# A change to a kernel

A Trainium2 kernel in Tile for eight cores. Each change is traced through the code before it is run; then its result is given, and at the end why.

## The inputs

From the reference program:

~~~python
D_MODEL = 2048
BATCH = 1
SEQ = 1024
DEPTH = 1
CTX_LEN = 256
GRID_W = 64
MIX_WIDTH = D_MODEL
POOL_WIDTH = MIX_WIDTH // 2
SSM_WIDTH = MIX_WIDTH - POOL_WIDTH
POOL_WINDOWS = (2, 4, 8, 16)
POOL_GROUPS = len(POOL_WINDOWS)
POOL_GROUP_W = POOL_WIDTH // POOL_GROUPS
SSM_GROUP_CH = 16
SSM_GROUPS = SSM_WIDTH // SSM_GROUP_CH
SSM_STATE = 64
DT_MIN = 1e-3
DT_MAX = 1e-1
EPS = 1e-6
kernel_name = "hybrid_pool_s5_prefix_dit_block"
_drawn_inputs = setup_float32
def setup_float32(seed: int = 0) -> dict:
    key = jax.random.key(0)
    k = jax.random.split(key, 24)
    nrm = jax.random.normal
    D, G, N, H = D_MODEL, SSM_GROUPS, SSM_STATE, SSM_GROUP_CH
    n_idx = jnp.arange(N, dtype=jnp.float32)
    return {
        "x": nrm(k[0], (BATCH, SEQ, D), jnp.float32),
        "c": nrm(k[1], (BATCH, D), jnp.float32),
        "ctx": nrm(k[2], (BATCH, CTX_LEN, D), jnp.float32),
        "c_ctx": nrm(k[3], (D,), jnp.float32),
        "ada_w": nrm(k[4], (DEPTH, D, 3 * D), jnp.float32) * (0.5 * D ** -0.5),
        "ada_b": 0.01 * nrm(k[5], (DEPTH, 3 * D), jnp.float32),
        "norm_g": 1.0 + 0.01 * nrm(k[6], (DEPTH, D), jnp.float32),
        "in_w": nrm(k[7], (DEPTH, D, 2 * MIX_WIDTH), jnp.float32) * D ** -0.5,
        "pool_w": nrm(k[8], (DEPTH, POOL_GROUPS, POOL_GROUP_W, POOL_GROUP_W), jnp.float32) * POOL_GROUP_W ** -0.5,
        "pool_scale": 1.0 + 0.1 * nrm(k[9], (DEPTH, POOL_WIDTH), jnp.float32),
        "s5_lam_re": -0.5 + 0.01 * nrm(k[10], (DEPTH, 2, G, N), jnp.float32),
        "s5_lam_im": jnp.pi * n_idx + 0.01 * nrm(k[11], (DEPTH, 2, G, N), jnp.float32),
        "s5_log_dt": jax.random.uniform(k[12], (DEPTH, 2, G), jnp.float32,
                                        minval=math.log(DT_MIN), maxval=math.log(DT_MAX)),
        "s5_b_re": nrm(k[13], (DEPTH, 2, G, N, H), jnp.float32) * (2 * H) ** -0.5,
        "s5_b_im": nrm(k[14], (DEPTH, 2, G, N, H), jnp.float32) * (2 * H) ** -0.5,
        "s5_c_re": nrm(k[15], (DEPTH, 2, G, H, N), jnp.float32) * N ** -0.5,
        "s5_c_im": nrm(k[16], (DEPTH, 2, G, H, N), jnp.float32) * N ** -0.5,
        "s5_d": nrm(k[17], (DEPTH, SSM_WIDTH), jnp.float32),
        "glu_w": nrm(k[18], (DEPTH, SSM_WIDTH, 2 * SSM_WIDTH), jnp.float32) * SSM_WIDTH ** -0.5,
        "glu_b": 0.01 * nrm(k[19], (DEPTH, 2 * SSM_WIDTH), jnp.float32),
        "out_w": nrm(k[20], (DEPTH, MIX_WIDTH, D), jnp.float32) * MIX_WIDTH ** -0.5,
        "final_g": 1.0 + 0.01 * nrm(k[21], (D,), jnp.float32),
    }
def setup_float32(seed=0):
    import zlib
    import numpy as np
    out = dict(_drawn_inputs(seed))
    spreads = {}
    factors = {'ctx': 64.0,
     'c_ctx': 64.0,
     'ada_b': 8.0,
     'norm_g': 31.402,
     'pool_scale': 4.068,
     's5_lam_re': 64.0,
     's5_lam_im': 54.392,
     's5_log_dt': 64.0,
     's5_b_re': 64.0,
     's5_b_im': 64.0,
     's5_c_re': 64.0,
     's5_c_im': 64.0,
     'glu_b': 64.0,
     'final_g': 29.898}
    for name, (base, spread) in spreads.items():
        noise = np.random.default_rng([zlib.crc32(name.encode()), seed]).standard_normal(out[name].shape)
        drawn = base * np.exp(spread * noise) if base else spread * noise
        out[name] = __import__('jax').numpy.asarray(drawn.astype(out[name].dtype))
    for name, factor in factors.items():
        out[name] = (out[name] * factor).astype(out[name].dtype)
    return out
def setup_inputs():
    return {k: jnp.asarray(v).astype(jnp.bfloat16) for k, v in setup_float32(0).items()}
~~~

## The kernel

This version passes the check below. Parts that the changes do not touch are left out, as marked.

~~~python
import math
import ml_dtypes
import numpy as np
import concourse.bass as bass
import concourse.tile as tile
from concourse import mybir
from concourse.replica_groups import get_dma_mask_from_physical, logical_to_physical_core_id, CoreAddress
BF = mybir.dt.bfloat16
F32 = mybir.dt.float32
ACT = mybir.ActivationFunctionType
OP = mybir.AluOpType
GROUPS = [list(range(8))]
EPS = 1e-6
MAGIC = 12582912.0
TWO_PI = 6.2831845
def input_shard_spec():
    A = ("core_a", "core_b", "hbm")
    return {
        "x": (None, A, None),
        "ctx": (None, A, None),
# ... lines 21 to 54 left out
            return np.clip(t + h, 0, n) - np.clip(t - h, 0, n)
        cc = (cnt(16)[:, None] * cnt(64)[None, :]).reshape(128, 8)
        small[core, :, 0:8] = -cc
        small[core, :, 8:24] = 1.0 / cnt(16)
        small[core, :, 24:88] = 1.0 / cnt(64)
    return strip.reshape(8, 128, 1136), small
SHARE = {
    "adaS": "A0", "adaG": "A0", "bpa0": "A0", "adaH": "A1", "bpa1": "A1",
    "w_ps": "W0", "bsaP0": "W0", "w_zz": "W1", "bsaP1": "W1",
# ... lines 64 to 70 stand in the diff
ENG = mybir.EngineType
def kernel(tc, ins, outs):
    with tc.manual_schedule(engines={ENG.PE, ENG.Pool, ENG.SP, ENG.DVE, ENG.Activation}):
        _body(tc, ins, outs)
def _body(tc, ins, outs):
    nc = tc.nc
    V, S, G, PE, SY = nc.vector, nc.scalar, nc.gpsimd, nc.tensor, nc.sync
    half = np.arange(128) < 64
    k8 = np.arange(8)
# ... lines 80 to 83 left out
    iota_d = nc.inline_tensor(np.tile(np.arange(160), (128, 1)).astype(np.float32), "iota_c")
# ... lines 85 to 88 left out
    with tc.sbuf_pool(name="sb", bufs=1) as sb, tc.psum_pool(name="ps", bufs=8) as pp:
        def T(shape, dt, name, tag=None):
            return sb.tile(shape, dt, name=name, tag=tag or SHARE.get(name, name))
        def edge(inst, dep, kind):
            tc.add_manual_dep(inst.ins, dep.ins.name, mybir.DependencyInfo(kind, mybir.DependencyReason.DATA), reason="issue order")
            return inst
        def after(inst, dep):
            return edge(inst, dep, mybir.DependencyClass.Sync)
        def bank(name, dt=F32):
            return pp.tile([128, 512 if dt == F32 else 1024], dt, name=name, tag="bank")
        xr = T([128, 2048], BF, "xr")
        cr = T([32, 2048], BF, "cr")
        cv = T([128, 2, 2], BF, "cv")
        etab = T([128, 18], F32, "etab")
        iota = T([128, 160], F32, "iota")
        ident = T([128, 128], BF, "ident")
# ... lines 105 to 109 left out
        w_ps = T([128, 16, 2, 128], BF, "w_ps")
# ... lines 111 to 117 left out
        one = T([128, 1], F32, "one")
        hpi = T([128, 1], F32, "hpi")
        warm = T([128, 1], F32, "warm")
        Qxt = T([128, 2, 8, 15, 16], BF, "Qx")
        Qx = [Qxt[:, 0], Qxt[:, 1]]
        xaf = [T([128, 4128], BF, f"xa{j}") for j in range(4)]
        xa = [t[:, 0:4096].rearrange("p (r f) -> p r f", r=8) for t in xaf]
        aw = ins["ada_w"][0].rearrange("(k p) c -> p k c", p=128)
        iw = ins["in_w"][0].rearrange("(k p) c -> p k c", p=128)
        S.dma_start(out=cv[:, :, 0], in_=ins["c"][0].rearrange("(k p) -> p k", p=128))
        S.dma_start(out=cv[:, :, 1], in_=ins["c_ctx"][:].rearrange("(k p) -> p k", p=128))
        SY.dma_start(out=xr[:], in_=ins["x"][0])
        G.memset(one[:], 1.0)
        G.memset(rowsA[:], 0.0)
        SY.dma_start(out=ident[:], in_=ident_d[:])
        SY.dma_start(out=rowsA[0:8, :].rearrange("g (d n) -> g d n", d=2), in_=ins["s5_lam_re"][0].rearrange("d g n -> g d n"))
        SY.dma_start(out=rowsA[8:16, :].rearrange("g (d n) -> g d n", d=2), in_=ins["s5_lam_im"][0].rearrange("d g n -> g d n"))
        SY.dma_start(out=ldt[:], in_=ins["s5_log_dt"][0].rearrange("d g -> g d"))
        SY.dma_start(out=adaS[:], in_=aw[:, :, 2048:4096])
        SY.dma_start(out=etab[:], in_=table_d[:])
        SY.dma_start(out=adaH[:], in_=aw[:, :, 0:2048])
        SY.dma_start(out=rowsB[0:16, :], in_=ins["norm_g"][0].rearrange("(j p) -> j p", p=128))
        SY.dma_start(out=rowsB[16:48, :], in_=ins["ada_b"][0, 0:4096].rearrange("(j p) -> j p", p=128))
        pid = SY.partition_id()
        G.memset(ones[:], 1.0)
        for t in xaf:
            G.memset(t[:, 4096:4128], 0.0)
        S.activation(out=warm[:], in_=one[:], func=ACT.Sqrt)
        V.memset(hpi[:], math.pi / 2)
# ... lines 147 to 151 left out
        def inv_rms(ss, n, name):
            rin = T([128, 1], F32, name + "_rin")
            V.tensor_scalar(out=rin[0:n, :], in0=ss[0:n, :], scalar1=1.0 / 2048, scalar2=EPS, op0=OP.mult, op1=OP.add)
# ... lines 155 to 157 left out
        V.tensor_copy(out=rowsA[32:40, :].rearrange("g (d n) -> g d n", d=2), in_=ldt[:].unsqueeze(2).broadcast_to([8, 2, 64]))
        b = bank("colp", BF)
        PE.transpose(b[:, 0:40], rowsA[:], ident[0:40, 0:40])
        cols = T([128, 40], F32, "cols")
        V.tensor_copy(out=cols[:], in_=b[:, 0:40])
# ... lines 163 to 167 left out
        S.activation(out=th[:], in_=cvf, func=ACT.Tanh, scale=0.5)
        lre, lim, ldc = cols[:, 0:8], cols[:, 8:16], cols[:, 32:40]
        dt = T([128, 8], F32, "dt")
        S.activation(out=dt[:], in_=ldc, func=ACT.Exp)
        for h in range(4):
            V.tensor_scalar(out=xn[:, 512 * h:512 * h + 512], in0=xr[:, 512 * h:512 * h + 512], scalar1=rin[:], scalar2=None, op0=OP.mult)
        xt = [T([128, 16, 4, 8], BF, f"xt{j}") for j in range(4)]
        ct = T([128, 16, 32], BF, "ct")
        ca = T([128, 8, 16, 32], BF, "ca")
        xtp = []
        for j in range(4):
            b = bank(f"xtp{j}", BF)
            for q in range(4):
                PE.transpose(b[:, 128 * q:128 * q + 128], xn[:, 128 * (4 * j + q):128 * (4 * j + q) + 128], ident[:])
            xtp.append(b)
        def xt_copy(e, j):
            return e(out=xt[j][:].rearrange("p c k e -> p k c e"), in_=xtp[j][:, 0:512].rearrange("p (k c e) -> p k c e", k=4, c=16))
        xt_copy(S.copy, 0)
        V.tensor_scalar(out=th[:], in0=th[:], scalar1=1.0, scalar2=0.5, op0=OP.add, op1=OP.mult)
        sc = T([128, 2, 2], BF, "sc")
        V.tensor_tensor(out=sc[:].rearrange("p a b -> p (a b)"), in0=th[:], in1=cvf, op=OP.mult)
        ar = T([128, 8], F32, "ar")
        rho = T([128, 8], F32, "rho")
        V.tensor_tensor(out=ar[:], in0=lre, in1=dt[:], op=OP.mult)
        V.tensor_tensor(out=rho[:], in0=lim, in1=dt[:], op=OP.mult)
        ang = T([128, 8, 18], F32, "ang")
        mag = T([128, 8, 18], F32, "mag")
        tmpa = T([128, 8, 18], F32, "tmpa")
        tmp8 = T([128, 8], F32, "tmp8")
        eb = etab[:].unsqueeze(1).broadcast_to([128, 8, 18])
        V.tensor_tensor(out=mag[:], in0=ar[:].unsqueeze(2).broadcast_to([128, 8, 18]), in1=eb, op=OP.mult)
        V.tensor_scalar(out=rho[:], in0=rho[:], scalar1=1.0 / (2.0 * math.pi), scalar2=None, op0=OP.mult)
        def frac(eng, out, in_, tmp):
            eng.tensor_scalar(out=tmp, in0=in_, scalar1=MAGIC, scalar2=MAGIC, op0=OP.add, op1=OP.subtract)
            eng.tensor_tensor(out=out, in0=in_, in1=tmp, op=OP.subtract)
        S.activation(out=mag[:], in_=mag[:], func=ACT.Exp)
        frac(V, rho[:], rho[:], tmp8[:])
        V.tensor_tensor(out=ang[:], in0=rho[:].unsqueeze(2).broadcast_to([128, 8, 18]), in1=eb, op=OP.mult)
        frac(V, ang[:], ang[:], tmpa[:])
        absa = T([128, 8, 18], F32, "absa")
        V.scalar_tensor_tensor(out=absa[:], in0=ang[:], scalar=0.25, in1=ang[:], op0=OP.is_gt, op1=OP.subtract)
        shp = T([128, 64], F32, "shp")
        def ada(src, i):
            b = bank(f"ada{i}")
            first = None
            for j in range(16):
                for k in range(2):
                    m = PE.matmul(b[:, 2 * j:2 * j + 2], src[:, k, 128 * j:128 * j + 128], sc[:, k], start=k == 0, stop=k == 1)
                    first = first or m
            return b, first
        def load_ps(j, dep):
            ks = slice(4 * j, 4 * j + 4)
            for w in range(2):
                d = SY.dma_start(out=w_ps[:, ks, w], in_=iw[:, ks, bass.ds(pid * 128 + 1024 * w, 128)])
                if w == 0 and dep is not None:
                    after(d, dep)
# ... lines 224 to 247 stand in the diff
        den = T([128, 8], F32, "den")
        t0 = T([128, 8], F32, "t0")
        t1 = T([128, 8], F32, "t1")
        t2 = T([128, 8], F32, "t2")
        fr = T([128, 8], F32, "fr")
        fi = T([128, 8], F32, "fi")
        V.tensor_tensor(out=den[:], in0=lre, in1=lre, op=OP.mult)
        V.tensor_tensor(out=t0[:], in0=lim, in1=lim, op=OP.mult)
        V.tensor_tensor(out=den[:], in0=den[:], in1=t0[:], op=OP.add)
        V.reciprocal(out=den[:], in_=den[:])
        V.tensor_scalar(out=t0[:], in0=Are[:, :, 16], scalar1=-1.0, scalar2=None, op0=OP.add)
        V.tensor_tensor(out=t1[:], in0=t0[:], in1=lre, op=OP.mult)
        V.tensor_tensor(out=t2[:], in0=Aim[:, :, 16], in1=lim, op=OP.mult)
        V.tensor_tensor(out=t1[:], in0=t1[:], in1=t2[:], op=OP.add)
        V.tensor_tensor(out=fr[:], in0=t1[:], in1=den[:], op=OP.mult)
        V.tensor_tensor(out=t1[:], in0=Aim[:, :, 16], in1=lre, op=OP.mult)
        V.tensor_tensor(out=t2[:], in0=t0[:], in1=lim, op=OP.mult)
        V.tensor_tensor(out=t1[:], in0=t1[:], in1=t2[:], op=OP.subtract)
        V.tensor_tensor(out=fi[:], in0=t1[:], in1=den[:], op=OP.mult)
        s3 = [128, 8, 16]
        bbr = T(s3, F32, "bbr")
        bbi = T(s3, F32, "bbi")
        u0 = T(s3, F32, "u0")
        b = bank("colb", BF)
        PE.transpose(b[:, 0:48], rowsB[:], ident[0:48, 0:48])
        colb = T([128, 48], F32, "colb")
        V.tensor_copy(out=colb[:], in_=b[:, 0:48])
        Cr = T([128, 8, 16], BF, "Cr")
        Ci = T([128, 8, 16], BF, "Ci")
        nCi = T([128, 8, 16], BF, "nCi")
        mod = T([128, 2, 16, 2], F32, "mod")
        rt = T([128, 8, 160], F32, "rt")
        rtu = T([128, 8, 160], F32, "rtu")
        CT = T([128, 8, 160], BF, "CT")
        ST = T([128, 8, 160], BF, "ST")
        DD = T([128, 8, 8, 16], BF, "DD")
        R8 = T([128, 8, 160], F32, "R8")
        s4 = [128, 8, 8, 16]
        eQr, eQi, ePr, ePi = Are[:, :, 0:8], Aim[:, :, 0:8], Are[:, :, 8:16], Aim[:, :, 8:16]
        m0 = T(s4, F32, "m0")
        m1 = T(s4, F32, "m1")
        m0p = T(s4, F32, "m0p")
        m1p = T(s4, F32, "m1p")
        Qc = [T(s4, BF, "Qcr"), T(s4, BF, "Qci")]
        Pm = [T(s4, BF, "Pr"), T(s4, BF, "Pni")]
        def outer(e, ta, tb, out, A0, B0, A1, B1, op):
            def ex(a):
                return a.unsqueeze(3).broadcast_to(s4)
            def bx(x):
                return x.unsqueeze(2).broadcast_to(s4)
            e.tensor_tensor(out=ta, in0=ex(A0), in1=bx(B0), op=OP.mult)
            e.tensor_tensor(out=tb, in0=ex(A1), in1=bx(B1), op=OP.mult)
            yield None
            yield e.tensor_tensor(out=out, in0=ta, in1=tb, op=op)
        def xchg(outs_, ins_, sem, pattern, gather):
            cc_.remote_dma_broadcast_einops(outs_, ins_, remote_sem=sem, **{"repeat" if gather else "rearrange": pattern})
            cc_.wait_inc(sem, 16, acquire=[outs_])
        def xkv(k):
            return xa[k // 4].rearrange("p r (c k e) -> p k (r c) e", k=4, e=8)[:, k % 4]
        def modulate(j):
# ... lines 308 to 315 stand in the diff
        def spread(i):
            S.copy(out=Qx[i][0:64, :, 0:8], in_=Qc[i][0:64])
            S.copy(out=Qx[i][64:128, :, 7:15], in_=Qc[i][64:128])
        with tc.collective(replica_groups=GROUPS, shared_outs=[sg[:], ca[:]] + xa, sems=6) as cc_:
            def xgather(j):
                xchg(xa[j], xt[j][:].rearrange("p c k e -> p (c k e)"), cc_.sems[2 + j], "R p f -> S p R f", True)
# ... lines 322 to 337 stand in the diff
            V.tensor_tensor(out=u0[:], in0=Bi[:], in1=fib, op=OP.mult)
            V.tensor_tensor(out=bbr[:], in0=bbr[:], in1=u0[:], op=OP.subtract)
            V.tensor_tensor(out=bbi[:], in0=Bi[:], in1=frb, op=OP.mult)
# ... lines 341 to 346 stand in the diff
                PE.transpose(b[:, 128 * i:128 * i + 128], crow[:, i], ident[:])
            V.tensor_copy(out=Cr[:].rearrange("p a b -> p (a b)"), in_=b[:, 0:128])
# ... lines 349 to 383 stand in the diff
            for g4 in range(4):
                for i in range(2):
# ... lines 386 to 419 stand in the diff
            for k in range(8):
                o = (g % 4) * 128 + k * 16
                for i in range(2):
                    lw = Qx[i][:, g].rearrange("p e c -> p (e c)")[:, (7 - k) * 16:(7 - k) * 16 + 128]
                    PE.matmul(tts[g // 4][:, o:o + 16], lw, (Cr, nCi)[i][:, g], start=i == 0, stop=i == 1)
        def toeplitz_add(gh):
            t = TT[:, 4 * gh:4 * gh + 4].rearrange("p a b -> p (a b)")
# ... lines 427 to 438 stand in the diff
        gw = T([128, 8, 2, 128], BF, "gw")
        rows2 = T([32, 128], BF, "rows2")
        fgb = T([128, 256], BF, "fgb")
        pw = T([128, 4, 2, 256], BF, "pw")
        ow = T([128, 16, 256], BF, "ow")
        for z in range(2):
            d = SY.dma_start(out=w_z[z], in_=iw[:, :, bass.ds(pid * 128 + 2048 + 1024 * z, 128)])
            if z == 0:
                after(d, qlast)
        SY.dma_start(out=smallc[:], in_=small_d[bass.ds(pid, 1)].squeeze(0))
        SY.dma_start(out=strip[:].rearrange("p a b -> p (a b)"), in_=strip_d[bass.ds(pid, 1)].squeeze(0))
        SY.dma_start(out=rows2[0:16, :], in_=ins["ada_b"][0, 4096:6144].rearrange("(j p) -> j p", p=128))
        SY.dma_start(out=rows2[16:24, :], in_=ins["pool_scale"][0].rearrange("(j p) -> j p", p=128))
        for y in range(2):
            SY.dma_start(out=rows2[24 + 4 * y:28 + 4 * y, :], in_=ins["glu_b"][0, 1024 * y:1024 * y + 1024].rearrange("(j p) -> j p", p=128)[bass.ds(pid, 1), :].broadcast_to([4, 128]))
        SY.dma_start(out=adaG[:], in_=aw[:, :, 4096:6144])
        for y in range(2):
            SY.dma_start(out=gw[:, :, y], in_=ins["glu_w"][0].rearrange("(k p) c -> p k c", p=128)[:, :, bass.ds(pid * 128 + 1024 * y, 128)])
        SY.dma_start(out=pw[:], in_=ins["pool_w"][0].rearrange("q (i p) c -> p q i c", p=128))
        SY.dma_start(out=ow[:], in_=ins["out_w"][0].rearrange("(k p) c -> p k c", p=128))
        SY.dma_start(out=fgb[:], in_=ins["final_g"][bass.ds(pid * 256, 256)].partition_broadcast(128))
        invc = T([128, 16, 64], F32, "invc")
        G.tensor_tensor(out=invc[:], in0=smallc[:, 8:24].unsqueeze(2).broadcast_to([128, 16, 64]), in1=smallc[:, 24:88].unsqueeze(1).broadcast_to([128, 16, 64]), op=OP.mult)
        Vt = T([128, 2, 8, 160], BF, "Vt")
        R8v = R8[:].rearrange("p a b -> p (a b)")
        def summaries(gh):
            for g in range(4 * gh, 4 * gh + 4):
                b = bank(f"vps{g}")
                for i in range(2):
                    o = 160 * i
                    PE.matmul(b[0:64, o:o + 160], QT[:, g, i, 0:64], U[:, g, :], start=True, stop=True)
                    PE.matmul(b[64:128, o:o + 32], QT[:, g, i, 64:128], U[:, g, 31::-1], start=True, stop=True)
                    PE.matmul(b[64:128, o + 32:o + 160], QT[:, g, i, 64:128], U[:, g, 159:31:-1], start=True, stop=True)
                (V.tensor_copy if g in (1, 3) else S.copy)(out=Vt[:, :, g, :], in_=b[:, 0:320].rearrange("p (i c) -> p i c", i=2))
# ... lines 473 to 476 left out
        def scan(gh):
            q = slice(4 * gh, 4 * gh + 4)
            ctb = CT[:, q].unsqueeze(1).broadcast_to([128, 2, 4, 160])
            V.tensor_tensor(out=w1[:, :, q], in0=Vt[:, :, q], in1=ctb, op=OP.mult)
            V.tensor_tensor(out=w2[:, 0, q], in0=Vt[:, 1, q], in1=ST[:, q], op=OP.mult)
            V.tensor_tensor(out=w2[:, 1, q], in0=Vt[:, 0, q], in1=ST[:, q], op=OP.mult)
            V.tensor_tensor(out=w1[:, 0, q], in0=w1[:, 0, q], in1=w2[:, 0, q], op=OP.add)
            V.tensor_tensor(out=w1[:, 1, q], in0=w1[:, 1, q], in1=w2[:, 1, q], op=OP.subtract)
            for i in range(2):
                V.tensor_tensor_scan(out=gs[:, i, q].rearrange("p a b -> p (a b)"), data0=R8v[:, 640 * gh:640 * gh + 640],
                                     data1=w1[:, i, q].rearrange("p a b -> p (a b)"), initial=0.0, op0=OP.mult, op1=OP.add)
            V.tensor_tensor(out=w1[:, :, q], in0=gs[:, :, q], in1=ctb, op=OP.mult)
            V.tensor_tensor(out=w2[:, 0, q], in0=gs[:, 1, q], in1=ST[:, q], op=OP.mult)
            V.tensor_tensor(out=w2[:, 1, q], in0=gs[:, 0, q], in1=ST[:, q], op=OP.mult)
            for i, op in ((0, OP.subtract), (1, OP.add)):
                V.tensor_tensor(out=hs[0:64, i, q], in0=w1[0:64, i, q, 31:159], in1=w2[0:64, i, q, 31:159], op=op)
                V.tensor_tensor(out=hs[64:128, i, q], in0=w1[64:128, i, q, 158:30:-1], in1=w2[64:128, i, q, 158:30:-1], op=op)
        y_sb = T([128, 8, 8, 16], BF, "y_sb")
        def readout(gh):
            b = bank(f"yps{gh}")
            n = 0
            for g4 in range(4):
                g = 4 * gh + g4
                o = b[:, 128 * g4:128 * g4 + 128]
                for lw, rw in ((U[:, g, 32:160], TT[:, g]), (hs[:, 0, g], Pm[0][:, g].rearrange("p k c -> p (k c)")), (hs[:, 1, g], Pm[1][:, g].rearrange("p k c -> p (k c)"))):
                    PE.matmul(o, lw, rw, start=n == 0, stop=n == 11)
                    n += 1
            S.activation(out=y_sb[:, :, 4 * gh:4 * gh + 4, :].rearrange("p k g h -> p g k h"),
                         in_=b[:].rearrange("p (g k h) -> p g k h", g=4, k=8), func=ACT.Gelu_apprx_tanh)
        zs = [T([128, 1024], BF, f"zs{z}") for z in range(2)]
        def z_part(z):
            acc = [bank(f"zp{z}{h}") for h in range(2)]
            for k in range(16):
                for h in range(2):
                    PE.matmul(acc[h][:], w_z[z][:, k], xkv(k)[:, 64 * h:64 * h + 64], start=k == 0, stop=k == 15)
            return acc
        def z_silu(z, acc):
            zt = T([128, 2, 512], F32, f"zt{z}")
            for h in range(2):
                S.activation(out=zt[:, h], in_=acc[h][:], func=ACT.Tanh, scale=0.5)
                V.scalar_tensor_tensor(out=zs[z][:, 512 * h:512 * h + 512], in0=zt[:, h], scalar=1.0, in1=acc[h][:], op0=OP.add, op1=OP.mult)
        summaries(0)
        summaries(1)
        upc = T([128, 2, 8, 128], BF, "upc")
        up, ucnt = upc[:, 0], upc[:, 1]
        for q in range(4):
            src = ups[q][:].rearrange("p (k w c) -> p w k c", k=2, w=2)[:, 0]
            S.copy(out=up[:, 2 * q:2 * q + 2], in_=src)
            for i in range(2):
                S.mul(out=ucnt[:, 2 * q + i], in_=src[:, i], mul=smallc[:, 2 * q + i:2 * q + i + 1])
# ... lines 527 to 533 stand in the diff
        win = [bank(f"win{h}") for h in range(2)]
        for h in range(2):
            for e in range(8):
                PE.matmul(win[h][:], up[:, e], strip[:, 8 * h:8 * h + 8, 7 - e:71 - e], start=e == 0, stop=False)
            for e in range(8):
                PE.matmul(win[h][:].rearrange("p (j e) -> p e j", e=8)[:, e], ucnt[:, e], ident[:, 64 * h:64 * h + 64], start=False, stop=e == 7)
        wn = T([128, 1024], BF, "wn")
        mT = T([128, 1024], BF, "mT")
        for h in range(2):
            S.copy(out=wn[:, 512 * h:512 * h + 512], in_=win[h][:])
            G.tensor_tensor(out=mT[:, 512 * h:512 * h + 512], in0=wn[:, 512 * h:512 * h + 512], in1=invc[:, 8 * h:8 * h + 8].rearrange("p a b -> p (a b)"), op=OP.mult)
        b = bank("ada2")
        for j in range(16):
            for k in range(2):
                PE.matmul(b[:, j:j + 1], adaG[:, k, 128 * j:128 * j + 128], sc[:, k, 0:1], start=k == 0, stop=k == 1)
        gp = T([128, 16], F32, "gp")
        S.copy(out=gp[:], in_=b[:, 0:16])
        b = bank("colp2", BF)
        PE.transpose(b[:, 0:32], rows2[:], ident[0:32, 0:32])
        cols2 = T([128, 32], F32, "cols2")
        S.copy(out=cols2[:], in_=b[:, 0:32])
        hb = T([128, 1], F32, "hb")
        S.mul(out=hb[:], in_=cols2[:, 28:29], mul=0.5)
        S.activation(out=warm[:], in_=one[:], func=ACT.Gelu_apprx_tanh)
        gg = T([128, 8, 16], F32, "gg")
# ... lines 559 to 597 stand in the diff
        vpid = nc.s_assert_within(V.partition_id(), min_val=0, max_val=7)
        gdg = T([128, 2, 128], BF, "gdg")
        for i in range(2):
            V.tensor_scalar(out=gdg[:, i], in0=ident[:], scalar1=gcl[:, bass.ds(2 * vpid + i, 1)], scalar2=None, op0=OP.mult)
        zp = z_part(1)
        z_silu(1, zp)
        del zp
        b = bank("gbc")
        PE.matmul(b[:, 0:256], ones[:], gdg[:].rearrange("p a b -> p (a b)"), start=True, stop=True)
        gbc = T([128, 2, 256], BF, "gbc_sb")
        V.tensor_scalar(out=gbc[:, 0], in0=b[:, 0:256], scalar1=0.5, scalar2=None, op0=OP.mult)
# ... lines 609 to 633 stand in the diff
        sst = T([128, 8], F32, "sst")
        eps = T([128, 1], F32, "eps")
        V.memset(eps[:], EPS)
        def out_block(r):
            b = bank(f"ops{r}")
            for k in range(16):
                lw = bpa[k // 4][:, r, k % 4] if k < 8 else bsa[r // 2][:, k - 8, 128 * (r % 2):128 * (r % 2) + 128]
                PE.matmul(b[:, 0:256], lw, ow[:, k], start=k == 0, stop=k == 15)
            vr = v[:, r % 4]
            V.tensor_tensor(out=vr, in0=b[:, 0:256], in1=xres[:, r], op=OP.add)
            S.activation(out=vj[:], in_=vr, func=ACT.Square, accum_out=sst[:, r:r + 1])
            S.copy(out=fin[:, r, 256:257], in_=sst[:, r:r + 1])
            V.tensor_tensor(out=fin[:, r, 0:256], in0=vr, in1=fgb[:], op=OP.mult)
        def send(r):
            G.tensor_tensor(out=fin[:, r, 257:258], in0=sst[:, r:r + 1], in1=fin[:, r, 256:257], op=OP.subtract)
            rv = recv[r // 2][:, r % 2]
            for arm in tc.SwitchCoreId([mybir.EngineType.Pool], n=128):
                pnc, rid, mask = _route(arm, 0)
                cc_.remote_dma(rv[:, arm.logical % 8], fin[:, r], remote_sem=cc_.sems[r], pid=pnc, routing_id=rid, dma_engine_mask=mask)
                if arm.logical % 8 == 0:
                    cc_.wait_inc(cc_.sems[r], sum(_engines(arm, c) for c in range(8)), acquire=[rv])
        rs = T([128, 8], F32, "rs")
        def finish(r):
            rv = recv[r // 2][:, r % 2]
            o = rs[:, r:r + 1]
            V.tensor_reduce(out=o, in_=rv[:, :, 256:258], axis=mybir.AxisListType.XY, op=OP.add)
            V.tensor_scalar(out=o, in0=o, scalar1=0.0, scalar2=None, op0=OP.max)
            S.activation(out=o, in_=o, func=ACT.Sqrt, scale=1.0 / 2048, bias=eps[:])
        def scale(r):
            rv = recv[r // 2][:, r % 2]
# ... lines 664 to 675 stand in the diff
            scale(r)
~~~

## The check

Each version is built for the chip and then run in the instruction-level simulator with its race detector on. The run must end, and the outputs must be finite and agree with the reference within bounds. A version can fail by a data race, a semaphore race, a deadlock, NaN or inf, wrong values, a read of memory that it has not written, or a refusal by the build. The simulator fills memory that was never written with NaN and refuses most reads of bytes that still belong to an earlier tile. Tile gives a tile its slot at its first write; tiles of one tag take their slots in the order in which the code first writes them, while other ready work may be reordered; a deadlock over slots is found when the kernel is built.

## Change 1, to the kernel above

~~~diff
--- before.py
+++ after.py
@@ -64,7 +64,7 @@
     "xa0": "X0", "xa1": "X1", "xa2": "X2", "xa3": "X3",
     "ca": "CA", "ow": "CA", "cn": "CN", "gw": "CN",
     "rt": "R0", "w1": "R0", "v": "R0", "rtu": "R1", "w2": "R1", "m0": "M0", "Vt": "M0", "m1": "M1", "hs": "M1",
-    "Qx": "QX", "Qcr": "QC0", "y_sb": "YS", "wn": "YS", "zt0": "XN", "zt1": "XN", "mA": "QC0", "Qci": "QC1", "zA": "QC1", "DD": "DD", "bp": "DD",
+    "Qx": "QX", "Qcr": "QC0", "y_sb": "YS", "wn": "YS", "zt0": "XN", "zt1": "XN", "mA": "QC0", "Qci": "QC1", "zA": "QC1", "DD": "DD", "bp": "DD", "hct": "QT",
     "u_sb": "US", "zs0": "US", "ucT": "UC", "zs1": "UC", "QT": "QT", "xres": "QT", "xr": "XR", "fin": "XR",
     "yT0": "xt0", "yT1": "xt1", "sgm": "xt2", "yg": "xt3", "junk": "J", "m0p": "J", "invc": "J", "cr": "CR", "m1p": "XN", "pw": "CR", "xn": "XN", "upc": "XN",
 }
@@ -224,24 +224,21 @@
         bS, _ = ada(adaS, 0)
         bH, mH = ada(adaH, 1)
         load_ps(0, mH)
+        SY.dma_start(out=iota[:], in_=iota_d[:])
         for d in range(2):
             SY.dma_start(out=Br[64 * d:64 * d + 64], in_=ins["s5_b_re"][0, d].rearrange("g n c -> n g c"))
             SY.dma_start(out=Bi[64 * d:64 * d + 64], in_=ins["s5_b_im"][0, d].rearrange("g n c -> n g c"))
         for i, nm in enumerate(("s5_c_re", "s5_c_im")):
             SY.dma_start(out=crow[:, i].rearrange("p (d n) -> p d n", d=2), in_=ins[nm][0].rearrange("d g h n -> (g h) d n"))
         SY.dma_start(out=drow[:], in_=ins["s5_d"][0].partition_broadcast(128))
+        SY.dma_start(out=cr[:], in_=ins["ctx"][0])
         load_ps(1, None)
-        SY.dma_start(out=cr[:], in_=ins["ctx"][0])
-        SY.dma_start(out=iota[:], in_=iota_d[:])
         V.tensor_copy(out=shp[:, 0:32], in_=bS[:, 0:32])
-        for j in range(1, 4):
-            xt_copy(V.tensor_copy, j)
         sg = T([128, 8, 64], F32, "sg")
         Are = T([128, 8, 18], F32, "Are")
         Aim = T([128, 8, 18], F32, "Aim")
         S.activation(out=Aim[:], in_=ang[:], func=ACT.Sin, scale=TWO_PI)
         S.activation(out=Are[:], in_=absa[:], func=ACT.Sin, scale=-TWO_PI, bias=hpi[:])
-        S.activation(out=warm[:], in_=one[:], func=ACT.Sqrt)
         S.copy(out=shp[:, 32:64], in_=bH[:, 0:32])
         V.tensor_tensor(out=Are[:], in0=Are[:], in1=mag[:], op=OP.mult)
         V.tensor_tensor(out=Aim[:], in0=Aim[:], in1=mag[:], op=OP.mult)
@@ -308,8 +305,8 @@
             for k in range(4 * j, 4 * j + 4):
                 V.tensor_scalar(out=xkv(k), in0=xkv(k), scalar1=mod[:, 0, k, 0:1], scalar2=mod[:, 1, k, 0:1], op0=OP.mult, op1=OP.add)
         ups = [bank(f"ups{h}") for h in range(4)]
-        def proj(j):
-            for k in range(4 * j, 4 * j + 4):
+        def proj(j, n=4, s=0):
+            for k in range(4 * j + s, 4 * j + n):
                 xv = xkv(k)
                 for e in range(8):
                     PE.matmul(ups[e // 2][:, 256 * (e % 2):256 * (e % 2) + 256], xv[:, :, e], w_ps[:, k].rearrange("p a b -> p (a b)"), start=k == 0 and e % 2 == 0, stop=k == 15 and e % 2 == 1)
@@ -322,16 +319,20 @@
             xgather(0)
             xchg(sg[:], shp[:], cc_.sems[0], "R p f -> S p R f", True)
             G.memset(Qxt[:].rearrange("p a b c d -> p (a b c d)").bitcast(F32), 0.0)
-            xgather(1)
-            xgather(2)
             gcol, adab = colb[:, 0:16], colb[:, 16:48]
             V.tensor_reduce(out=mod[:].rearrange("p i a b -> p (i a b)"), in_=sg[:].rearrange("p r f -> p f r"), axis=mybir.AxisListType.X, op=OP.add)
             V.tensor_tensor(out=mod[:, 0], in0=mod[:, 0], in1=adab[:, 16:32].unsqueeze(2).broadcast_to([128, 16, 2]), op=OP.add)
             V.tensor_tensor(out=mod[:, 1], in0=mod[:, 1], in1=adab[:, 0:16].unsqueeze(2).broadcast_to([128, 16, 2]), op=OP.add)
-            modc = V.scalar_tensor_tensor(out=mod[:, 0], in0=mod[:, 0], scalar=1.0, in1=gcol.unsqueeze(2).broadcast_to([128, 16, 2]), op0=OP.add, op1=OP.mult)
+            V.scalar_tensor_tensor(out=mod[:, 0], in0=mod[:, 0], scalar=1.0, in1=gcol.unsqueeze(2).broadcast_to([128, 16, 2]), op0=OP.add, op1=OP.mult)
+            for j in range(1, 4):
+                for k in range(4):
+                    m = S.activation(out=xt[j][:, :, k], in_=xtp[j][:, 128 * k:128 * k + 128].rearrange("p (c e) -> p c e", e=8), func=ACT.Identity,
+                                     scale=mod[:, 0, 4 * j + k, 0:1], bias=mod[:, 1, 4 * j + k, 0:1])
+                    if k == 0 and j > 1:
+                        load_ps(j, m)
+                xgather(j)
+            G.tensor_tensor(out=rt[:], in0=ang[:, :, 17:18].broadcast_to([128, 8, 160]), in1=iota[:].unsqueeze(1).broadcast_to([128, 8, 160]), op=OP.mult)
             modulate(0)
-            load_ps(2, modc)
-            load_ps(3, None)
             proj(0)
             frb, fib = fr[:].unsqueeze(2).broadcast_to(s3), fi[:].unsqueeze(2).broadcast_to(s3)
             V.tensor_tensor(out=bbr[:], in0=Br[:], in1=frb, op=OP.mult)
@@ -341,6 +342,10 @@
             V.tensor_tensor(out=u0[:], in0=Br[:], in1=fib, op=OP.mult)
             V.tensor_tensor(out=bbi[:], in0=bbi[:], in1=u0[:], op=OP.add)
             c_ss = square_sum(cr[:], 32, "rc")
+            frac(V, rt[:], rt[:], rtu[:])
+            V.scalar_tensor_tensor(out=rtu[:], in0=rt[:], scalar=0.25, in1=rt[:], op0=OP.is_gt, op1=OP.subtract)
+            S.activation(out=ST[:], in_=rt[:], func=ACT.Sin, scale=TWO_PI)
+            S.activation(out=CT[:], in_=rtu[:], func=ACT.Sin, scale=-TWO_PI, bias=hpi[:])
             cin = inv_rms(c_ss, 32, "rc")
             b = bank("crowp", BF)
             for i in range(2):
@@ -349,35 +354,32 @@
             V.tensor_copy(out=Ci[:].rearrange("p a b -> p (a b)"), in_=b[:, 128:256])
             V.tensor_scalar(out=nCi[:], in0=Ci[:], scalar1=-1.0, scalar2=None, op0=OP.mult)
             V.tensor_scalar(out=cn[:], in0=cr[:], scalar1=cin[0:32, :], scalar2=None, op0=OP.mult)
+            S.copy(out=R8[:], in_=mag[:, :, 17:18].broadcast_to([128, 8, 160]))
+            qi = outer(G, m0p[:], m1p[:], Qc[1][:], eQr, bbi[:], eQi, bbr[:], OP.add)
+            next(qi)
+            qlast = next(qi)
+            for _ in outer(V, m0[:], m1[:], Qc[0][:], eQr, bbr[:], eQi, bbi[:], OP.subtract):
+                pass
+            proj(1)
+            proj(2, 2)
             b = bank("ctp", BF)
             for q in range(16):
                 PE.transpose(b[:, 32 * q:32 * q + 32], cn[:, 128 * q:128 * q + 128], ident[0:32, 0:32])
-            S.copy(out=ct[:].rearrange("p a b -> p (a b)"), in_=b[:, 0:512])
-            S.copy(out=R8[:], in_=mag[:, :, 17:18].broadcast_to([128, 8, 160]))
-            qi = outer(G, m0p[:], m1p[:], Qc[1][:], eQr, bbi[:], eQi, bbr[:], OP.add)
-            next(qi)
-            xgather(3)
-            qlast = next(qi)
+            cs = [128, 16, 32]
+            hct = T(cs, F32, "hct")
+            V.tensor_tensor(out=hct[:], in0=b[:, 0:512].rearrange("p (a b) -> p a b", a=16), in1=mod[:, 0, :, 1:2].broadcast_to(cs), op=OP.mult)
+            V.tensor_tensor(out=ct[:], in0=hct[:], in1=mod[:, 1, :, 1:2].broadcast_to(cs), op=OP.add)
             xchg(ca[:], ct[:], cc_.sems[1], "R p k t -> S p R k t", True)
         G.memset(R8[:, :, 0:1], 0.0)
-        G.tensor_tensor(out=rt[:], in0=ang[:, :, 17:18].broadcast_to([128, 8, 160]), in1=iota[:].unsqueeze(1).broadcast_to([128, 8, 160]), op=OP.mult)
-        for Z in (outer(V, m0[:], m1[:], Qc[0][:], eQr, bbr[:], eQi, bbi[:], OP.subtract),
-                  outer(G, m0p[:], m1p[:], Pm[0][:], ePr, Cr[:], ePi, Ci[:], OP.subtract),
+        for Z in (outer(G, m0p[:], m1p[:], Pm[0][:], ePr, Cr[:], ePi, Ci[:], OP.subtract),
                   outer(G, m0p[:], m1p[:], Pm[1][:], ePr, nCi[:], ePi, Cr[:], OP.subtract)):
             for _ in Z:
                 pass
         G.tensor_tensor(out=DD[:], in0=ident[:].rearrange("p (k h) -> p k h", k=8).unsqueeze(1).broadcast_to([128, 8, 8, 16]),
                         in1=drow[:].rearrange("p (g h) -> p g h", g=8).unsqueeze(2).broadcast_to([128, 8, 8, 16]), op=OP.mult)
+        spread(1)
         spread(0)
-        spread(1)
-        modulate(1)
-        proj(1)
-        frac(V, rt[:], rt[:], rtu[:])
-        modulate(2)
-        proj(2)
-        V.scalar_tensor_tensor(out=rtu[:], in0=rt[:], scalar=0.25, in1=rt[:], op0=OP.is_gt, op1=OP.subtract)
-        S.activation(out=ST[:], in_=rt[:], func=ACT.Sin, scale=TWO_PI)
-        S.activation(out=CT[:], in_=rtu[:], func=ACT.Sin, scale=-TWO_PI, bias=hpi[:])
+        proj(2, 4, 2)
         QT = T([128, 8, 2, 128], BF, "QT")
         for gh in range(2):
             b = bank(f"qtp{gh}", BF)
@@ -386,34 +388,29 @@
                     o = (g4 * 2 + i) * 128
                     PE.transpose(b[:, o:o + 128], Qc[i][:, 4 * gh + g4].rearrange("p k c -> p (k c)"), ident[:])
             (S.copy if gh else V.tensor_copy)(out=QT[:, 4 * gh:4 * gh + 4].rearrange("p a b c -> p (a b c)"), in_=b[:])
-        modulate(3)
         hc = ca
-        for k in range(16):
-            if k % 8 < 3:
-                S.activation(out=hc[:, :, k], in_=ca[:, :, k], func=ACT.Identity, scale=mod[:, 0, k, 1:2], bias=mod[:, 1, k, 1:2])
-            else:
-                V.tensor_scalar(out=hc[:, :, k], in0=ca[:, :, k], scalar1=mod[:, 0, k, 1:2], scalar2=mod[:, 1, k, 1:2], op0=OP.mult, op1=OP.add)
-        proj(3)
-        u_sb = T([128, 8, 8, 16], BF, "u_sb")
-        for q in range(4):
-            (V.tensor_copy if q % 2 else S.copy)(out=u_sb[:, :, 2 * q:2 * q + 2, :].rearrange("p g k c -> p k g c"),
-                                                in_=ups[q][:].rearrange("p (k w g c) -> p w k g c", k=2, w=2, g=8)[:, 1])
+        proj(3, 2)
         ucp = bank("ucp")
         for k in range(16):
             PE.matmul(ucp[:, 0:256], w_ps[:, k, 1], hc[:, :, k], start=k == 0, stop=k == 15)
         uc = T([128, 8, 32], BF, "uc")
         S.copy(out=uc[:].rearrange("p e (r c) -> p r c e", r=8), in_=ucp[:, 0:256].rearrange("p (r c e) -> p r c e", r=8, e=8))
+        proj(3, 4, 2)
+        b = bank("uctp", BF)
+        for e in range(8):
+            PE.transpose(b[0:32, 128 * e:128 * e + 128], uc[:, e], ident[:])
+        ucT = T([32, 8, 8, 16], BF, "ucT")
+        u_sb = T([128, 8, 8, 16], BF, "u_sb")
+        for q in range(4):
+            (V.tensor_copy if q % 2 else S.copy)(out=u_sb[:, :, 2 * q:2 * q + 2, :].rearrange("p g k c -> p k g c"),
+                                                in_=ups[q][:].rearrange("p (k w g c) -> p w k g c", k=2, w=2, g=8)[:, 1])
+        V.tensor_copy(out=ucT[:].rearrange("p g k c -> p k g c"), in_=b[0:32, :].rearrange("p (k g c) -> p k g c", k=8, g=8))
         U = T([128, 8, 160], BF, "U")
         b = bank("utp", BF)
         for g in range(8):
             PE.transpose(b[:, 128 * g:128 * g + 128], u_sb[:, g].rearrange("p k c -> p (k c)"), ident[:])
         V.tensor_copy(out=U[:, 0:4, 32:160], in_=b[:, 0:512].rearrange("p (g c) -> p g c", g=4))
         S.copy(out=U[:, 4:8, 32:160], in_=b[:, 512:1024].rearrange("p (g c) -> p g c", g=4))
-        b = bank("uctp", BF)
-        for e in range(8):
-            PE.transpose(b[0:32, 128 * e:128 * e + 128], uc[:, e], ident[:])
-        ucT = T([32, 8, 8, 16], BF, "ucT")
-        V.tensor_copy(out=ucT[:].rearrange("p g k c -> p k g c"), in_=b[0:32, :].rearrange("p (k g c) -> p k g c", k=8, g=8))
         TT = T([128, 8, 128], BF, "TT")
         tts = [bank("ttp0")]
         def toeplitz(g):
@@ -427,12 +424,10 @@
             S.copy(out=t, in_=tts[gh][:])
             G.tensor_tensor(out=t, in0=t, in1=DD[:, 4 * gh:4 * gh + 4].rearrange("p a b c -> p (a b c)"), op=OP.add)
         toeplitz(0)
-        toeplitz(1)
         b = bank("uctp2", BF)
         for g in range(8):
             PE.transpose(b[:, 32 * g:32 * g + 32], ucT[:, g].rearrange("p k c -> p (k c)"), ident[0:32, 0:32])
         S.copy(out=U[:, :, 0:32], in_=b[:, 0:256].rearrange("p (g c) -> p g c", g=8))
-        toeplitz(2)
         adaG = T([128, 2, 2048], BF, "adaG")
         smallc = T([128, 88], F32, "smallc")
         strip = T([128, 16, 71], BF, "strip")
@@ -527,7 +522,7 @@
         scan(0)
         scan(1)
         tts.append(bank("ttp1"))
-        for g in range(3, 8):
+        for g in range(1, 8):
             toeplitz(g)
         for gh in range(2):
             toeplitz_add(gh)
@@ -559,39 +554,37 @@
         xres = T([128, 8, 256], BF, "xres")
         mA = T([128, 8, 128], BF, "mA")
         zA = T([128, 8, 128], BF, "zA")
-        zp = z_part(0)
-        z_silu(0, zp)
-        del zp
-        with tc.collective(replica_groups=GROUPS, shared_outs=[zA[:], xres[:], gg[:], mA[:]], sems=4) as cc_:
+        ya = [T([128, 8, 512], BF, f"ya{h}") for h in range(2)]
+        bpa = [T([128, 8, 4, 128], BF, f"bpa{h}") for h in range(2)]
+        with tc.collective(replica_groups=GROUPS, shared_outs=[zA[:], xres[:], gg[:], mA[:]] + [t[:] for t in ya + bpa], sems=8) as cc_:
             xchg(xres[:], xr[:].rearrange("p (s f) -> p s f", s=8), cc_.sems[1], "R p S f -> S p R f", False)
             xchg(mA[:], mT[:].rearrange("p (s t) -> p s t", s=8), cc_.sems[3], "R p S t -> S p R t", False)
             xchg(gg[:], gp[:], cc_.sems[2], "R p f -> S p R f", True)
+            zp = z_part(0)
+            z_silu(0, zp)
+            del zp
             xchg(zA[:], zs[0][:].rearrange("p (s t) -> p s t", s=8), cc_.sems[0], "R p S t -> S p R t", False)
-        readout(0)
-        readout(1)
-        yT = [T([128, 512], BF, f"yT{h}") for h in range(2)]
-        b = bank("ytp", BF)
-        for e in range(8):
-            PE.transpose(b[:, 128 * e:128 * e + 128], y_sb[:, e].rearrange("p g h -> p (g h)"), ident[:])
-        for h in range(2):
-            (V.tensor_copy if h else S.copy)(out=yT[h][:].rearrange("p (c e) -> p e c", e=8), in_=b[:].rearrange("p (e c) -> p e c", e=8)[:, :, 64 * h:64 * h + 64])
-        ya = [T([128, 8, 512], BF, f"ya{h}") for h in range(2)]
-        with tc.collective(replica_groups=GROUPS, shared_outs=[t[:] for t in ya], sems=2) as cc_:
+            readout(0)
+            readout(1)
+            yT = [T([128, 512], BF, f"yT{h}") for h in range(2)]
+            b = bank("ytp", BF)
+            for e in range(8):
+                PE.transpose(b[:, 128 * e:128 * e + 128], y_sb[:, e].rearrange("p g h -> p (g h)"), ident[:])
             for h in range(2):
-                xchg(ya[h][:], yT[h][:], cc_.sems[h], "R p f -> S p R f", True)
-        bp = T([128, 8, 128], BF, "bp")
-        pbk = [bank(f"pbk{h}") for h in range(2)]
-        for j in range(8):
-            q, o = j // 2, j % 2
-            for i in range(2):
-                PE.matmul(pbk[j // 4][:, 128 * (j % 4):128 * (j % 4) + 128], pw[:, q, i, 128 * o:128 * o + 128], mA[:, 2 * q + i], start=i == 0, stop=i == 1)
-        psc = cols2[:, 16:24]
-        for j in range(8):
-            V.scalar_tensor_tensor(out=bp[:, j], in0=pbk[j // 4][:, 128 * (j % 4):128 * (j % 4) + 128], scalar=psc[:, j:j + 1], in1=zA[:, j], op0=OP.mult, op1=OP.mult)
-        bpa = [T([128, 8, 4, 128], BF, f"bpa{h}") for h in range(2)]
-        with tc.collective(replica_groups=GROUPS, shared_outs=[t[:] for t in bpa], sems=2) as cc_:
+                (V.tensor_copy if h else S.copy)(out=yT[h][:].rearrange("p (c e) -> p e c", e=8), in_=b[:].rearrange("p (e c) -> p e c", e=8)[:, :, 64 * h:64 * h + 64])
             for h in range(2):
-                xchg(bpa[h][:], bp[:, 4 * h:4 * h + 4], cc_.sems[h], "R p k t -> S p R k t", True)
+                xchg(ya[h][:], yT[h][:], cc_.sems[4 + h], "R p f -> S p R f", True)
+            bp = T([128, 8, 128], BF, "bp")
+            pbk = [bank(f"pbk{h}") for h in range(2)]
+            for j in range(8):
+                q, o = j // 2, j % 2
+                for i in range(2):
+                    PE.matmul(pbk[j // 4][:, 128 * (j % 4):128 * (j % 4) + 128], pw[:, q, i, 128 * o:128 * o + 128], mA[:, 2 * q + i], start=i == 0, stop=i == 1)
+            psc = cols2[:, 16:24]
+            for j in range(8):
+                V.scalar_tensor_tensor(out=bp[:, j], in0=pbk[j // 4][:, 128 * (j % 4):128 * (j % 4) + 128], scalar=psc[:, j:j + 1], in1=zA[:, j], op0=OP.mult, op1=OP.mult)
+            for h in range(2):
+                xchg(bpa[h][:], bp[:, 4 * h:4 * h + 4], cc_.sems[6 + h], "R p k t -> S p R k t", True)
         gcl = T([128, 16], F32, "gcl")
         V.tensor_reduce(out=gcl[:], in_=gg[:].rearrange("p r f -> p f r"), axis=mybir.AxisListType.X, op=OP.add)
         V.tensor_tensor(out=gcl[:], in0=gcl[:], in1=cols2[:, 0:16], op=OP.add)
@@ -609,25 +602,7 @@
         V.tensor_scalar(out=gbc[:, 1], in0=b[:, 0:256], scalar1=0.25, scalar2=None, op0=OP.mult)
         for h in range(2):
             V.tensor_tensor(out=ow[:, 8 * h:8 * h + 8], in0=ow[:, 8 * h:8 * h + 8], in1=gbc[:, h:h + 1].broadcast_to([128, 8, 256]), op=OP.mult)
-        bs = [T([128, 256], BF, f"bs{q}") for q in range(4)]
-        bsaP = [T([128, 2, 8, 256], BF, f"bsaP{i}") for i in range(2)]
-        bsa = [bsaP[q // 2][:, q % 2] for q in range(4)]
-        for h in range(2):
-            gb = [bank(f"glu{h}{y}") for y in range(2)]
-            for y in (1, 0):
-                for k in range(8):
-                    PE.matmul(gb[y][:], gw[:, k, y], ya[h][:, k], start=k == 0, stop=k == 7)
-            sgm = T([128, 512], BF, "sgm")
-            yg = T([128, 512], BF, "yg")
-            S.activation(out=sgm[:], in_=gb[1][:], func=ACT.Tanh, scale=0.5, bias=hb[:])
-            V.scalar_tensor_tensor(out=yg[:], in0=gb[0][:], scalar=cols2[:, 24:25], in1=zs[1][:, 512 * h:512 * h + 512], op0=OP.add, op1=OP.mult)
-            for q in range(2):
-                V.scalar_tensor_tensor(out=bs[2 * h + q][:], in0=sgm[:, 256 * q:256 * q + 256], scalar=1.0, in1=yg[:, 256 * q:256 * q + 256], op0=OP.add, op1=OP.mult)
-        with tc.collective(replica_groups=GROUPS, shared_outs=bsa, sems=4) as cc_:
-            for q in range(4):
-                xchg(bsa[q], bs[q][:], cc_.sems[q], "R p f -> S p R f", True)
         recv = [t[:].rearrange("p (i r f) -> p i r f", i=2, r=8) for t in xaf]
-        S.activation(out=warm[:], in_=one[:], func=ACT.Sqrt)
         fin = T([128, 8, 258], BF, "fin")
         v = T([128, 4, 256], F32, "v")
         vj = T([128, 256], BF, "vj")
@@ -664,12 +639,29 @@
             V.reciprocal(out=rs[:, r:r + 1], in_=rs[:, r:r + 1])
             V.tensor_scalar(out=rv[:, :, 0:256], in0=rv[:, :, 0:256], scalar1=rs[:, r:r + 1], scalar2=None, op0=OP.mult)
             SY.dma_start(out=outs[0][0, 128 * r:128 * r + 128].rearrange("t (q f) -> t q f", q=8), in_=rv[:, :, 0:256])
-        with tc.collective(replica_groups=GROUPS, shared_outs=recv, sems=8) as cc_:
+        bs = [T([128, 256], BF, f"bs{q}") for q in range(4)]
+        bsaP = [T([128, 2, 8, 256], BF, f"bsaP{i}") for i in range(2)]
+        bsa = [bsaP[q // 2][:, q % 2] for q in range(4)]
+        with tc.collective(replica_groups=GROUPS, shared_outs=bsa + recv, sems=12) as cc_:
+            for h in range(2):
+                gb = [bank(f"glu{h}{y}") for y in range(2)]
+                for y in (1, 0):
+                    for k in range(8):
+                        PE.matmul(gb[y][:], gw[:, k, y], ya[h][:, k], start=k == 0, stop=k == 7)
+                sgm = T([128, 512], BF, "sgm")
+                yg = T([128, 512], BF, "yg")
+                S.activation(out=sgm[:], in_=gb[1][:], func=ACT.Tanh, scale=0.5, bias=hb[:])
+                V.scalar_tensor_tensor(out=yg[:], in0=gb[0][:], scalar=cols2[:, 24:25], in1=zs[1][:, 512 * h:512 * h + 512], op0=OP.add, op1=OP.mult)
+                for q in range(2):
+                    V.scalar_tensor_tensor(out=bs[2 * h + q][:], in0=sgm[:, 256 * q:256 * q + 256], scalar=1.0, in1=yg[:, 256 * q:256 * q + 256], op0=OP.add, op1=OP.mult)
+                    xchg(bsa[2 * h + q], bs[2 * h + q][:], cc_.sems[8 + 2 * h + q], "R p f -> S p R f", True)
+            S.activation(out=warm[:], in_=one[:], func=ACT.Sqrt)
             for r in range(8):
+                if r > 1:
+                    finish(r - 2)
                 out_block(r)
                 send(r)
                 if r > 1:
-                    finish(r - 2)
                     scale(r - 2)
         for r in (6, 7):
             finish(r)
~~~

### Trace

1. The diff, hunk by hunk.
   - `SHARE`: new name `hct` on tag QT.
   - Loads: `iota` and `cr` load earlier. The V copies of `xt1..3` and a warm Sqrt go.
   - `proj(j, n=4, s=0)` covers k from 4j+s to 4j+n.
   - First collective: `xt[1..3]` are written by S from `xtp[j]` with `mod`, then gathered. `load_ps(2)` and `load_ps(3)` depend on those activations. `rt` moves up.
   - `frac`/Sin for `ST` and `CT` move up.
   - `ct` is modulated through `hct` before its gather. The V `outer`, `proj(1)` and half of `proj(2)` move up.
   - `spread` order is swapped. `modulate(1..3)` and the modulation of `ca` go. `ucp`, `uctp` and `utp` are reordered.
   - `toeplitz(1)` and `toeplitz(2)` move behind the scans.
   - Three collectives merge into one with sems=8.
   - `bsa` and `recv` merge into one with sems=12. `finish(r-2)` moves ahead of `out_block(r)`.

2. `proj` trips. The calls give k=0..3, 4..7, then (2,2) 8..9, (2,4,2) 10..11, (3,2) 12..13 and (3,4,2) 14..15. All sixteen occur once, ascending. `start=k == 0 and e % 2 == 0` clears a bank once. At k=0, e odd finds clear bits and overwrites. That is the Trainium skill's PSUM idiom of `first_mm` only on the first matmul of a bank. `stop` falls at k=15. Between the pieces PE writes other banks (`crowp`, `ctp`, `qtp`, `ucp`), so no second start hits an `ups` bank.

3. Does modulation before the gather give the same numbers? `mod` sums `sg` over r, and `sg` is gathered from all eight cores, so every core holds the same `mod`. The activation writes `xt[j][:, :, k]`, [128,16,8], from columns 128k..128k+127 viewed `p (c e)`. This is the removed copy's mapping with c=16, e=8. The scale `mod[:, 0, 4*j+k, 0:1]` has the feature on the partition, as `modulate` had through `xkv(4j+k)`. For j=1,k=0 it is chunk 4; for j=3,k=3 it is chunk 15. Block 0 is gathered raw and `modulate(0)` still runs, so nothing is modulated twice. ScalarE may read bf16 from PSUM, and scale and bias are fp32 [128,1]. Values agree.

4. Context: `b[:, 0:512]` viewed (a=16, b=32) puts chunk q in row a. `mod[:, 0, :, 1:2]` is [128,16,1], broadcast along tokens; `mod[:, 1, :, 1:2]` is the shift. The first V instruction has one PSUM tensor and one SBUF tensor, and the second two SBUF tensors starting at partition 0. `hc = ca` now needs no modulation, and `ucp` reads it with cond 1 already applied. Equal up to rounding.

5. Tag QT: `hct` is 16·32·4 = 2048 B; `QT` and `xres` are 4096 B. First writes run `hct`, `QT`, `xres`. `hct`'s only reader is the next V instruction, ahead of the `QT` copies. No cycle and no growth.

6. Could the PSUM slots lock? `xtp1..3` now stay live until `mod` exists. In PE order come `colp` (freed by V), `xtp0..3`, `ada0`, `ada1`, `colb`: at most eight. The four `ups` banks follow in `proj(0)` and need releases from `xtp` or `ada`. Those come from the S copy of `xtp0`, the `shp` copies and the new S activations. The activations need `mod` on V, which needs the `sg` wait, `shp` and `colb`. None needs `proj(0)`. Later live sets are four `ups` plus some of `crowp`, `ctp`, one or two `qtp`, `ucp`, `uctp`, `utp`, `ttp0`, `uctp2`. At `summaries`, four `ups` and `ttp0` leave three for `vps`, as before. No cycle.

7. Queue cycles in the first collective. Pool: gather 0, `sg`, memset, gathers 1 to 3, `rt`, `qi`, `ca`. Gather 1 needs S activations, which need V's `mod`, which needs only the earlier `sg` and `colb`. V's `frac` waits for `rt`, hence for gather 3, which depends on S of all cores; those S instructions precede everything waiting on V's later work. `ca` needs `hct` on V after `ctp` on PE, which follows `proj(1)` and `proj(2, 2)`. These need gathers 1 and 2 and `load_ps(2, m)`. SY holds that load until an S activation; the `iota`, `Br`, `Bi`, `crow`, `drow` and `cr` loads are all queued earlier. `qlast` precedes the `w_z` loads. Everything advances.

8. Reads before writes. `rt` reads `ang` and `iota`, the latter loaded before. `ST` follows `frac`; `CT` follows the `rtu` instruction. `V outer` uses `bbr` and `bbi`, completed above it. `spread` follows both `Qc` and the `Qxt` memset. `R8` is copied before its memset of column 0. `modc` has no reader left in the printed lines. `ucT` is written by V after the `uctp` transposes and before `uctp2`. Every reader has a writer.

9. `toeplitz`: g=0 early, then 1..7, into `tts[g//4]`. Column block o is disjoint per g and each pair finishes before the next start clears bits; data stays. `toeplitz_add` follows all eight.

10. Merged second collective. Are all destinations free at entry? `bpa0` on A0 follows `adaG`, last read by the `ada2` matmuls above; `bpa1` on A1 follows `adaH`, read by `ada`. `mA` and `zA` follow `Qcr` and `Qci`, `xres` follows `QT`; their readers are all earlier. `ya` has no shared tag. Entry therefore waits on no work inside the block. Semaphores 0..3, 4..5 and 6..7 are distinct within sems=8. Pool order `xres`, `mA`, `gg`, `zA`, `ya`, `bpa`: `zA` needs `z_silu(0)`, `ya` needs readouts, `bpa` needs `mA` and `zA`, already awaited. `bp` on DD follows `toeplitz_add`'s read. `y_sb` on YS follows `wn`; `zt0` on XN follows `upc`. Closed.

11. Third collective: `bsaP0` over `w_ps` (8192 B each), `bsaP1` over `w_zz`, `recv` over `xaf`. Their last readers, `z_part(1)` with `w_z` and `xkv`, are emitted before entry, as `zp = z_part(1)` shows. Does opening `recv` earlier let a peer land in `xa` still being read? Entry stands behind that read, and sends come after. Semaphores: `bsa` uses 8..11, `send` 0..7; none shared. Whether twelve is allowed rests on unprinted builder code; the Trainium skill names 256 per core.

12. The tail: r=2 runs `finish(0)`, `out_block(2)`, `send(2)`, `scale(0)`; r=7 runs `finish(5)`. The wait for `recv(0)` stands in `send(0)`, before `finish(0)`. Of the tail's work a peer's `send(0)` needs only its own `out_block(0)`, so the V reduce cannot close a cycle. `scale` follows its `finish`. Rows 6 and 7 finish after the loop. At r=2 new arrivals go to `recv[1]`, while `finish(0)` reads `recv[0]`. `closure` names `bsa` and `recv` are bound before the first call.

13. No fault is found. The riskiest new access is the S write of `xt[1..3]` from banks held across the `sg` exchange; it closes because `xchg(sg[:], shp[:], ...)` precedes it and depends on none of the later PE work. Next is the longer shared-out list, whose earlier readers precede entry. What remains is the collective machinery that is not printed. The forecast is a pass.

Verdict before the run: it passes the check (chance of passing: 82 in 100).

### Result

The version passed the check.

## Why change 1 passed

A near version deadlocked:

~~~text
concourse.bass_interp.DeadlockException: Deadlock detected!
Tile hct_522 (needed by I-523, InstTensorTensor from kernel.py::370) is waiting for a slot of tag 'J' of pool 'sb' (bufs=1); all of that tag's slots are held by m0p_346.
Tile ow_690 (needed by I-703, InstDMACopy from kernel.py::453) is waiting for a slot of tag 'CA' of pool 'sb' (bufs=1); all of that tag's slots are held by ca_178.
If the tiles on a line above must be live at the same time, raise bufs= for their tag or give some of them another tag.
Core 0, ins I-524, InstTensorTensor from kernel.py::371 deadlocked waiting for instruction I-523, InstTensorTensor from kernel.py::370 to complete in instruction I-524
[cut]
~~~

From that version to this one:

~~~diff
--- before.py
+++ after.py
@@ -65,5 +65,5 @@
     "ca": "CA", "ow": "CA", "cn": "CN", "gw": "CN",
     "rt": "R0", "w1": "R0", "v": "R0", "rtu": "R1", "w2": "R1", "m0": "M0", "Vt": "M0", "m1": "M1", "hs": "M1",
-    "Qx": "QX", "Qcr": "QC0", "y_sb": "YS", "wn": "YS", "zt0": "XN", "zt1": "XN", "mA": "QC0", "Qci": "QC1", "zA": "QC1", "DD": "DD", "bp": "DD", "hct": "J",
+    "Qx": "QX", "Qcr": "QC0", "y_sb": "YS", "wn": "YS", "zt0": "XN", "zt1": "XN", "mA": "QC0", "Qci": "QC1", "zA": "QC1", "DD": "DD", "bp": "DD", "hct": "QT",
     "u_sb": "US", "zs0": "US", "ucT": "UC", "zs1": "UC", "QT": "QT", "xres": "QT", "xr": "XR", "fin": "XR",
     "yT0": "xt0", "yT1": "xt1", "sgm": "xt2", "yg": "xt3", "junk": "J", "m0p": "J", "invc": "J", "cr": "CR", "m1p": "XN", "pw": "CR", "xn": "XN", "upc": "XN",
@@ -216,10 +216,10 @@
                     first = first or m
             return b, first
-        iw4 = ins["in_w"][0].rearrange("(k p) (w c) -> p k w c", p=128, c=1024)
         def load_ps(j, dep):
             ks = slice(4 * j, 4 * j + 4)
-            d = SY.dma_start(out=w_ps[:, ks], in_=iw4[:, ks, 0:2, bass.ds(pid * 128, 128)])
-            if dep is not None:
-                after(d, dep)
+            for w in range(2):
+                d = SY.dma_start(out=w_ps[:, ks, w], in_=iw[:, ks, bass.ds(pid * 128 + 1024 * w, 128)])
+                if w == 0 and dep is not None:
+                    after(d, dep)
         bS, _ = ada(adaS, 0)
         bH, mH = ada(adaH, 1)
~~~

The place most easily broken is the slot of `hct`, the new tile that modulates the context. The rule comes from the message and the code: with `bufs=1`, a tile takes a tag's only slot at its first write, and the previous holder must have finished every access.

In the near version `hct` had tag `J`. The message says `hct_522` waits for `J`, "held by m0p_346". `m0p` is one tile, and its last accesses are the two `outer(G, m0p[:], m1p[:], Pm...` calls, written after `xchg(ca[:], ct[:], ...)`. That exchange sends `ct`, which I-524 makes from `hct`, and I-524 waits for I-523. The `Pm` work is written for Pool after the `ca` send, and its other inputs (`Are`, `Aim`, `Cr`, `Ci`, `nCi`) are written ahead of `hct`. Held behind that send in Pool's order, it could not let `m0p` be released until `hct` had been written. The cut message does not print the Pool end of the cycle. The wait of `ow_690` for `ca_178` is likely a consequence, since `ca` awaits its readers downstream.

`"hct": "QT"` removes the cycle. `hct` is the first tile written on `QT`; its only reader is the next V instruction, which makes `ct`, and the `QT` copies come later. The `load_ps` edit appears nowhere in the printed part of the message; the effect of that edit alone was not run.

On a chip. No chip run of this version is shown, and a pass in the simulator leaves that open.

The trace in hindsight. The forecast was right. Step 5 decided it: the order `hct`, `QT`, `xres`, with 2048 B against 4096 B, recounts correctly and closes the slot that the near version got wrong. Step 13 ranked another access as riskiest.

Step 7 is too wide in "gather 3, which depends on S of all cores": the Pool send needs this core's `xt[3]`, not the other cores'; their S work enters only through `sg`, in `mod`. `wait_inc` as called here only declares a coming count and holds no engine; later users of `xa[3]` wait.

Step 11 is false in "Their last readers, `z_part(1)`" as regards `w_ps`: its last reader is `proj(3, 4, 2)`, at k=15. Both lie before the collective, so the conclusion survives. That step also rested on the left-out definition of `w_z` and on unprinted entry behaviour.

The pass settles the builder's acceptance of `sems=12`.

To carry over. When a new temporary borrows a one-slot tag, check that the current holder's last access, including later reuse of the same scratch tile, does not sit behind work that needs the temporary.
